# A change to a kernel

A Trainium2 kernel in raw Bass. Each change is traced through the code before it is run; then its result is given, and at the end why.

## The inputs

From the reference program:

~~~python
D_MODEL = 1024
BATCH = 1
SEQ = 256
DEPTH = 1
A_HEADS = 8
A_KV_HEADS = 2
A_HEAD_DIM = 64
IDX_HEADS = 8
IDX_DIM = 64
TOPK_MAX = 256
B_HEADS = 8
B_HEAD_DIM = 64
A_WIDTH = A_HEADS * A_HEAD_DIM
B_WIDTH = B_HEADS * B_HEAD_DIM
MIX_WIDTH = A_WIDTH + B_WIDTH
A_KV_WIDTH = A_KV_HEADS * A_HEAD_DIM
IDX_Q_WIDTH = IDX_HEADS * IDX_DIM
IN_SPLITS = (A_WIDTH, A_KV_WIDTH, A_KV_WIDTH, IDX_Q_WIDTH, IDX_DIM, IDX_HEADS,
             B_WIDTH, B_WIDTH, B_WIDTH, B_HEADS)
IN_COLS = sum(IN_SPLITS)
Q_BLOCK = 128
N_GROUPS = 4
EXPERTS_PER_GROUP = 8
N_EXPERTS = N_GROUPS * EXPERTS_PER_GROUP
TOPK_EXPERT = 2
D_FF_EXPERT = D_MODEL // 4
N_MOD = 6
EPS = 1e-6
HG_HEADS = 4
HG_KDIM = 128
HG_VDIM = 128
HG_WIDTH = HG_HEADS * HG_KDIM
CHUNK = 32
LRU_WIDTH = 512
LRU_BLOCKS = 8
LRU_BLOCK_DIM = LRU_WIDTH // LRU_BLOCKS
CONV_WIDTH = 4
LRU_C = 8.0
D_MIX = HG_WIDTH + LRU_WIDTH
D_IN = 4 * HG_WIDTH + 2 * LRU_WIDTH
D_FF = -(-8 * D_MODEL // (3 * 256)) * 256
def setup_inputs(seed=0):
    out = dict(first_inputs(seed))
    for name, value in second_inputs(seed + 1).items():
        if name != "x":
            out[name + "_2"] = value
    return out
def setup_inputs(seed=0):
    import zlib
    import numpy as np
    out = dict(_drawn_inputs(seed))
    spreads = {}
    factors = {'g_mix': 2.753,
     'g_out_a': 8.0,
     'g_out_b': 8.0,
     'g_ffn': 7.174,
     'b_group': 8.0,
     'b_router': 8.0,
     'g_final': 15.637,
     'mix_norm_w_2': 3.579,
     'hg_norm_w_2': 24.143,
     'lru_ba_2': 55.975,
     'lru_bx_2': 40.81,
     'ffn_norm_w_2': 13.013,
     'final_norm_w_2': 7.468,
     'conv_b_2': 5.985}
    for name, (base, spread) in spreads.items():
        noise = np.random.default_rng([zlib.crc32(name.encode()), seed]).standard_normal(out[name].shape)
        drawn = base * np.exp(spread * noise) if base else spread * noise
        out[name] = __import__('jax').numpy.asarray(drawn.astype(out[name].dtype))
    for name, factor in factors.items():
        out[name] = (out[name] * factor).astype(out[name].dtype)
    return out
~~~

## The kernel

This version passes the check below. Parts that the changes do not touch are left out, as marked.

~~~python
from contextlib import ExitStack
import concourse.bass as bass
from concourse import mybir
F32 = mybir.dt.float32
I32 = mybir.dt.int32
U32 = mybir.dt.uint32
ALU = mybir.AluOpType
ACT = mybir.ActivationFunctionType
AX = mybir.AxisListType
ENG = mybir.EngineType
P = 128
L = 256
BLK = L // P
D = 1024
KT = D // P
EPS = 1e-6
HEADS = 8
# ... lines 18 to 22 left out
GROUPS, PER_GROUP = 4, 8
EXPERTS = GROUPS * PER_GROUP
FE = 256
PAIRS = 2 * L
WIN = 64
WINDOWS = L // WIN
COLS = PAIRS + WIN
# ... lines 30 to 38 left out
BIG = 3.0e38
SLOTS = 4
# ... lines 41 to 52 left out
LATE = ([("expert", e, 3) for e in range(EXPERTS)]
        + [("in2", 0, 1), ("in2", 1, 2), ("in2", 2, 1), ("in2", 3, 2)]
        + [("out2", c, 1) for c in range(2)] + [("ffn", c, 2) for c in range(FFN_N)]
# ... lines 56 to 63 stand in the diff
         + [(kind, c, dmas, n % SLOTS) for n, (kind, c, dmas) in enumerate(LATE)])
SLOT, ARRIVED = {}, {}
_counts = [0] * SLOTS
for _kind, _c, _dmas, _slot in ORDER:
    _counts[_slot] += 16 * _dmas
    SLOT[_kind, _c], ARRIVED[_kind, _c] = _slot, _counts[_slot]
assert EXPERTS % SLOTS == 0
PA_ROWS = {}
PB_ROWS = {}
# ... lines 73 to 81 left out
N_CONST, N_PAR_A, N_PAR, N_WR = 10, 5, 16, 5
# ... lines 83 to 89 left out
def build(nc, x, c, w_ada, b_ada, g_mix, w_in, b_forget, g_out_a, g_out_b, w_out, g_ffn, w_group,
# ... lines 91 to 93 left out
    with ExitStack() as ctx:
        def sb(name, shape, dt=F32):
            return ctx.enter_context(nc.sbuf_tensor(name, shape, dt))
        def sem(name):
            return ctx.enter_context(nc.semaphore(name))
        ring = sb("ring", [P, SLOTS, SLOT_F])
        xT = sb("xT", [P, KT, L])
        hT = sb("hT", [P, KT, L])
        sq = sb("sq", [P, KT, L])
        mixT = sb("mixT", [P, KT, L])
        tok = sb("tok", [P, BLK, D])
        ident = sb("ident", [P, P])
        ones = sb("ones", [P, P])
# ... lines 107 to 109 left out
        mod = sb("mod", [P, 48])
        gains = sb("gains", [P, 2, KT])
        silu_c = sb("silu_c", [P, KT])
        rstd = sb("rstd", [P, 2, L])
        small = sb("small", [P, 64])
        arena = sb("arena", [P, 15760])
        wins_i = sb("wins_i", [1, WINDOWS, EXPERTS + SLOTS], I32)
        flag_i = sb("flag_i", [1, 1], I32)
        idx_u = sb("idx_u", [P, 2, BLK, 8], U32)
        def cut(at, *shape):
            n = 1
            for s in shape:
                n *= s
            v = arena[:, at:at + n]
            if len(shape) == 2:
                v = v.rearrange("p (a b) -> p a b", b=shape[1])
            if len(shape) == 3:
                v = v.rearrange("p (a b c) -> p a b c", b=shape[1], c=shape[2])
            return v
# ... lines 129 to 151 left out
        head_row = cut(11648, HEADS, P)
# ... lines 153 to 161 left out
        xsT = cut(0, KT, COLS)
        xw = cut(4608, 2 * KT, 2 * WIN).rearrange("p (u k) n -> p u k n", u=2)
        y_sb = cut(6656, D)
        act_g = cut(7680, FE)
        act_e = cut(7936, FE)
        put = cut(8192, 2 * BLK, 2, WIN).rearrange("p (u b) h r -> p u b h r", u=2)
        turned = cut(10240, 2, 512)
        rank = cut(11264, BLK, EXPERTS + 2)
        w_all = cut(11332, BLK, EXPERTS + 2)
        pick = cut(9216, BLK, PAIRS)
        col_no = cut(13600, PAIRS)
# ... lines 173 to 180 stand in the diff
        k_ = cut(2048, HG, L)
# ... lines 182 to 200 left out
        tokf = tok[:].rearrange("p b d -> p (b d)")
# ... lines 202 to 215 left out
        def state(ch):
            return tokf[:, (ch - 1) * 512:ch * 512] if ch <= 4 else sqf[:, (ch - 5) * 512:(ch - 4) * 512]
        def piece(at, *shape):
            n = 1
            for v in shape:
                n *= v
# ... lines 222 to 230 stand in the diff
        counts = piece(304, EXPERTS)
# ... lines 232 to 241 stand in the diff
        w_top = piece(494, 2, BLK)
        wins_f = piece(498, EXPERTS)
        most = piece(530, 1)
        lb = small[:, 0:4]
        one_lb = small[:, 4:8]
# ... lines 247 to 255 left out
        tok_std = small[:, 38:40]
        ps = ctx.enter_context(nc.psum_tensor("ps", [P, 8, 512], F32))
        arrived = [sem(f"arrived{i}") for i in range(SLOTS)]
        chunk_used = sem("chunk_used")
# ... lines 260 to 266 left out
        x_there, par_a_there, par_there, wr_there, lru_there = sem("x_there"), sem("par_a_there"), sem("par_there"), sem("wr_there"), sem("lru_there")
        consts_ready = sem("consts_ready")
        pool_step, dve_step, act_step = sem("pool_step"), sem("dve_step"), sem("act_step")
# ... lines 270 to 280 stand in the diff
        forget_abs, forget_ln, log_f_ready = sem("forget_abs"), sem("forget_ln"), sem("log_f_ready")
        cum_done, cum_taken = sem("cum_done"), sem("cum_taken")
        logits_done, logits_taken, logits_ready = sem("logits_done"), sem("logits_taken"), sem("logits_ready")
        probs_ready, diag_ready = sem("probs_ready"), sem("diag_ready")
# ... lines 285 to 291 stand in the diff
        gather_done, gather_taken_a, gather_taken_v = sem("gather_done"), sem("gather_taken_a"), sem("gather_taken_v")
        ki_moved, k_moved = sem("ki_moved"), sem("k_moved")
        pad_ready = sem("pad_ready")
        windows_copied, rows_found = sem("windows_copied"), sem("rows_found")
        gate_up_used = sem("gate_up_used")
        gu_done, silu_done, act_ready = sem("gu_done"), sem("silu_done"), sem("act_ready")
        turn_done, turn_taken, y_taken_a, y_taken_v = sem("turn_done"), sem("turn_taken"), sem("y_taken_a"), sem("y_taken_v")
# ... lines 299 to 451 left out
        def _(pool):
# ... lines 453 to 481 left out
                      allow_small_or_imprecise_dtypes=True).then_inc(consts_ready, 1)
# ... lines 483 to 498 stand in the diff
                for odd in range(2):
# ... lines 500 to 503 left out
        def _(pe):
            def chunk_there(kind, c):
                pe.wait_ge(arrived[SLOT[kind, c]], ARRIVED[kind, c])
            def sum_squares(i, bank, col=0, tiles=range(KT), n=L):
                for k in tiles:
                    last = pe.matmul(ps[:, bank, col:col + n], lhsT=ones[:], rhs=sq[:, k, :],
                                     start=k == tiles[0], stop=k == tiles[-1])
                last.then_inc(ssq_ready, 1)
# ... lines 512 to 573 left out
            def ada_cols(c):
                n, at = ada_width(c) // 2 // P, ada_columns(c)[0]
# ... lines 576 to 581 stand in the diff
            def bank_of_unit():
# ... lines 583 to 767 left out
            def out_a(m):
                w = weights("out", m // 4, KT, 512)
                for k in range(4):
                    last = pe.matmul(ps[:, 4 + m // 2, (m % 2) * L:(m % 2 + 1) * L],
                                     lhsT=w[:, k, (m % 4) * P:(m % 4 + 1) * P], rhs=mixT[:, k, :],
                                     start=m % 2 == 0 and k == 0, stop=k == 3, skip_group_check=True)
                last.then_inc(mo_done, 1)
# ... lines 775 to 790 left out
            def out_part(kind, ch, half, tiles, last_of=None):
                w = weights(kind, ch, KT, 512)
                for m in tiles:
# ... lines 794 to 798 left out
                    if last_of is not None:
                        last.then_inc(mo_done, 1)
                        if m == tiles[-1]:
                            pe.wait_ge(mo_done, last_of)
                            pe.sem_inc(chunk_used, 1)
            pe.wait_ge(std_ready, STD["b"])
            for k in range(4):
                pe.wait_ge(pv_taken, 2 * k + 10)
# ... lines 807 to 853 stand in the diff
                        gu_w, _ = expert_weights(e0 + h)
                        last = pe.matmul(ps[WIN * h:WIN * (h + 1), 0, :].rearrange("p (g n) -> p g n", g=2),
                                         lhsT=xw[:, u, k, WIN * h:WIN * (h + 1)], rhs=gu_w[:, :, k, :],
                                         start=k == 0, stop=k == KT - 1)
                return last
            def turn(u):
                for b in range(BLK):
                    pe.transpose(ps[:, 1, FE + b * P:FE + (b + 1) * P], put[:, u, b].rearrange("p h r -> p (h r)"),
                                 ident[:])
                for f in range(2):
                    last = pe.transpose(ps[:, 1, f * P:(f + 1) * P], act_e[:, f * P:(f + 1) * P], ident[:])
                return last
            def down(e0, u):
                for half in range(2):
                    for k in range(2):
                        for h in range(2):
                            _, dn = expert_weights(e0 + h)
                            at = k * P + WIN * h
                            last = pe.matmul(ps[WIN * h:WIN * (h + 1), 2 + half, :], lhsT=turned[:, u, at:at + WIN],
                                             rhs=dn[:, k, half * 512:(half + 1) * 512], start=k == 0, stop=k == 1)
                return last
            def combine(u, tiles):
                for j in tiles:
# ... lines 877 to 911 stand in the diff
                        with pe.Fori(0, WINDOWS) as w:
                            n = i * (2 * WINDOWS) + w + u * WINDOWS
                            for h in range(2):
                                pe.wait_ge(arrived[e0 + h], i * 48 + ARRIVED["expert", e0 + h])
                            pe.wait_ge(windows_copied, n + 1)
                            gate_up(e0, 0).then_inc(gu_done, 1)
                            pe.wait_ge(act_ready, n + 2)
                            turn(0).then_inc(turn_done, 1)
                            pe.wait_ge(turn_taken, n + 1)
# ... lines 921 to 1106 left out
        def _(act):
# ... lines 1108 to 1119 left out
            def squares(i, src, ready, first, second):
                for half, n in ((0, first), (1, second)):
                    act.wait_ge(ready, n)
                    act.activation(sq[:, 4 * half:4 * half + 4, :], src[:, 4 * half:4 * half + 4, :], ACT.Square
                                   ).then_inc(sq_ready[i], 1)
            def std_of(i, n, bank=6, parts=1):
                act.wait_ge(ssq_ready, SSQ[i])
                act.activation(rstd[:].rearrange("p a t -> p (a t)")[:, 0:parts * L], ps[:, bank, 0:parts * L],
                               ACT.Sqrt, scale=1.0 / n, bias=EPS).then_inc(std_ready, 1)
            def add_shift(i, shift):
                for k in range(KT):
                    act.wait_ge(scaled[i], k + 1)
                    act.activation(hT[:, k, :], hT[:, k, :], ACT.Identity, bias=mod[:, shift + k:shift + k + 1]
                                   ).then_inc(h_ready[i], 1)
# ... lines 1134 to 1150 left out
            for k in (0, 1, 4, 5):
                act.activation(hT[:, k, :], ps[:, 4 + k // 2, (k % 2) * L:(k % 2 + 1) * L], ACT.Identity, bias=mod[:, k:k + 1],
                               scale=gains[:, 0, k:k + 1]).then_inc(h0_a, 1)
# ... lines 1154 to 1169 left out
            def take_row(c):
                act.wait_ge(ada_rows_done, c + 2)
                act.activation(row[:, 0:ada_width(c) // 2], ps[:, 7, 0:ada_width(c) // 2], ACT.Copy).then_inc(row_taken, 1)
# ... lines 1173 to 1177 left out
            load_par_b(("conv_w", conv_w_2[0].rearrange("w n -> (w n)")), ("conv_b", conv_b_2[0]), ("lru_ba", lru_ba_2[0]))
# ... lines 1179 to 1185 stand in the diff
            take(qI[:, 1, :], whole)
# ... lines 1187 to 1206 left out
            def softmax(p):
                for half in range(2):
# ... lines 1209 to 1212 left out
                    act.activation(prob[:, half, 0:P], logit[:, half, 0:P], ACT.Exp,
                                   bias=neg_max[:, n, 0:1], accum_out=p_sum[:, n, 0:1]).then_inc(act_step, 1)
# ... lines 1215 to 1263 left out
            mixed(6)
# ... lines 1265 to 1293 stand in the diff
                act.wait_ge(gu_done, n + 1)
                if y_sem is chunk_used:
                    act.sem_inc(gate_up_used, 1)
                act.wait_ge(act_ready, n + 1)
                act.activation(act_g, ps[:, 0, 0:FE], ACT.Silu).then_inc(silu_done, 1)
                act.wait_ge(turn_done, n + 1)
                act.activation(turned[:, u, :], ps[:, 1, :], ACT.Copy).then_inc(turn_taken, 1)
# ... lines 1301 to 1414 left out
        def _(ve):
            step = Count()
            def own(k=1):
                ve.wait_ge(dve_step, step.up(k))
            def rstd_of(i, parts=1):
                ve.wait_ge(std_ready, STD[i])
                r = rstd[:].rearrange("p a t -> p (a t)")[:, 0:parts * L]
                ve.reciprocal(r, r).then_inc(dve_step, 1)
                own()
            def scale(i, dst, gain):
                for k in range(KT):
                    ve.scalar_tensor_tensor(dst[:, k, :], xT[:, k, :], gain[:, k:k + 1], rstd[:, 0, :],
                                            ALU.mult, ALU.mult).then_inc(scaled[i], 1)
# ... lines 1428 to 1460 left out
            def ada_steps(c):
                w, part = weights("ada", c, KT, ada_width(c)), ada_part(c)
                ve.wait_ge(arrived[SLOT["ada", c]], ARRIVED["ada", c])
# ... lines 1464 to 1469 left out
                                            ).then_inc(ada_part_ready if k == DVE_K - 1 else dve_step, 1)
# ... lines 1471 to 1476 stand in the diff
            ve.wait_ge(par_tr, 2)
# ... lines 1478 to 1602 left out
            ve.wait_ge(std_ready, STD["a"])
            ve.reciprocal(rstd[:, 0, :], rstd[:, 0, :]).then_inc(dve_step, 1)
            own()
            for i in range(4):
                ve.wait_ge(mo_done, 2 * i + 2)
                ve.tensor_tensor(out_tmp[:, i % 2], ps[:, 4 + i, :].rearrange("p (k t) -> p k t", k=2),
                                 rstd[:, 0, :].unsqueeze(1).broadcast_to([P, 2, L]), ALU.mult).then_inc(dve_step, 1)
                own()
# ... lines 1611 to 1675 stand in the diff
            ve.tensor_tensor(prod, R_one, place.rearrange("p b e -> p (b e)").unsqueeze(1).broadcast_to(
                [P, 2, BLK * EXPERTS]), ALU.mult).then_inc(dve_step, 1)
            own()
            ve.tensor_reduce(cols.rearrange("p c b -> p (c b)"), prod.rearrange("p c (b e) -> p (c b) e", b=BLK),
                             AX.X, ALU.add).then_inc(dve_step, 1)
            own()
            for b in range(BLK):
                if b:
                    ve.wait_ge(pick_ready, b)
                ve.tensor_scalar(tmp_cols, col_no, cols[:, 1, b:b + 1], None, ALU.is_equal).then_inc(dve_step, 1)
                own()
                ve.scalar_tensor_tensor(pick[:, b, :], col_no, cols[:, 0, b:b + 1], tmp_cols, ALU.is_equal, ALU.add
                                        ).then_inc(pick_ready, 1)
            for w in range(WINDOWS):
# ... lines 1690 to 1697 stand in the diff
            own()
            ve.reciprocal(w_top[:, 0, :], w_top[:, 0, :]).then_inc(dve_step, 1)
            own()
            ve.tensor_tensor(w_top[:, 1, :], w_top[:, 0, :], e_diff, ALU.mult).then_inc(dve_step, 1)
# ... lines 1702 to 1705 left out
            for ch in range(2):
                for b in range(BLK):
                    ve.scalar_tensor_tensor(w_all[:, b, 0:EXPERTS], R_one[:, ch, b * EXPERTS:(b + 1) * EXPERTS],
# ... lines 1709 to 1728 stand in the diff
            def result():
                ve.tensor_copy(y_sb[:, 512:1024], ps[:, 3, :]).then_inc(y_taken_v, 1)
            def load(lo, n):
# ... lines 1732 to 1744 stand in the diff
                        gated(i * 2 + u)
                        windows(i * 2 + (u + 1), 1 - u, starts[2 * u:2 * u + 2], i * SLOTS + (2 * u + 2), None)
                        ve.wait_ge(chunk_used, i * SLOTS + (2 * u + 2))
                        result()
            with ve.Else():
# ... lines 1750 to 1756 stand in the diff
            for j in range(KT):
                ve.wait_ge(comb_done, j // 2 + 1)
                ve.scalar_tensor_tensor(xT[:, j, :], ps[:, 4 + j // 2, (j % 2) * L:(j % 2 + 1) * L], mod[:, 40 + j:41 + j], xT[:, j, :], ALU.mult,
                                        ALU.add).then_inc(comb_taken, 1)
            for k in range(KT):
                if k % 4 == 0:
                    ve.wait_ge(sq_ready[2], k // 4 + 1)
# ... lines 1764 to 1945 left out
~~~

## The check

Each version is built for the chip and then run in the instruction-level simulator with its race detector on. The run must end, and the outputs must be finite and agree with the reference within bounds. A version can fail by a data race, a semaphore race, a deadlock, NaN or inf, wrong values, a read of memory that it has not written, or a refusal by the build. The simulator fills memory that was never written with NaN and refuses most reads of bytes that still belong to an earlier tile.

## Change 1, to the kernel above

~~~diff
--- before.py
+++ after.py
@@ -56,8 +56,10 @@
         + [("down", c, 1) for c in range(DOWN_N)])
 NUMBER = {(kind, c): n for n, (kind, c, _) in enumerate(LATE)}
 ADA0_OWN = (3, 4, 6)
-STD = {"tok": 1, "b": 2, "a": 3, 1: 4, 3: 5, 2: 6, 4: 7, 6: 8}
-SSQ = {"b": 1, "a": 2, 1: 3, 3: 4, 2: 5, 4: 6, 6: 7}
+STD = {"tok": 1, "b": 2, "a": 3, 3: 4, 2: 5, 4: 6, 6: 7}
+SSQ = {"b": 1, "a": 2, 3: 3, 2: 4, 4: 5, 6: 6}
+GROUP_COLS = 8
+ROUTE_COLS = GROUP_COLS + EXPERTS
 ORDER = ([("ada0", 0, 3, 0), ("ada0", 5, 1, 1), ("ada0", 7, 1, 2), ("in", 0, 1, 3), ("ada", 0, 1, 0), ("in", 1, 1, 1), ("in", 2, 2, 2), ("ada", 1, 1, 0), ("in", 3, 2, 3),
           ("ada", 2, 1, 1), ("ada", 3, 1, 0), ("in", 4, 1, 2), ("ada", 4, 1, 1), ("ada", 5, 1, 0),
           ("out", 0, 1, 1), ("out", 1, 1, 3)]
@@ -173,8 +175,8 @@
         strict = cut(14112, P)
         tmp_cols = cut(14240, PAIRS)
         route = cut(14752, 624)
-        wr = sb("wr", [P, KT, GROUPS + EXPERTS])
-        brow = sb("brow", [1, 8 + GROUPS + EXPERTS])
+        wr = sb("wr", [P, KT, ROUTE_COLS])
+        brow = sb("brow", [1, 8 + ROUTE_COLS])
         n1k = HG * L
         raw_q = cut(0, HG, L)
         f_ = cut(1024, HG, L)
@@ -222,9 +224,10 @@
             v = route[:, at:at + n]
             return v.rearrange("p (a b) -> p a b", b=shape[1]) if len(shape) == 2 else (
                 v.rearrange("p (a b c) -> p a b c", b=shape[1], c=shape[2]) if len(shape) == 3 else v)
-        g8 = piece(0, BLK, 8)
         g_top = piece(16, BLK, 8)
-        e_log = piece(32, BLK, EXPERTS)
+        lg_all = piece(532, BLK, ROUTE_COLS)
+        g8 = lg_all[:, :, 0:GROUP_COLS]
+        e_log = lg_all[:, :, GROUP_COLS:ROUTE_COLS]
         e_top = piece(96, BLK, 8)
         R_one = piece(112, 2, BLK * EXPERTS)
         R_chosen = piece(240, BLK, EXPERTS)
@@ -232,10 +235,16 @@
         upto = piece(336, EXPERTS)
         starts_f = piece(368, EXPERTS)
         place = piece(400, BLK, EXPERTS)
-        g_one = piece(464, BLK, GROUPS)
+        g_exp = piece(464, BLK, GROUPS)
         g_pen = piece(472, BLK, GROUPS)
         cols = piece(480, 2, BLK)
         e_idx = piece(484, BLK, 2)
+        c_tok = cut(12960, ROUTE_COLS)
+        p16 = cut(12928, 16)
+        shift_q = small[:, 52:60]
+        shift_rows = tokf[0:KT, 1920:2048]
+        shift_part = tokf[:, 1920:2048]
+        raw_rows = rstd[:, 1, :]
         g_idx = piece(488, BLK)
         g_sum = piece(490, BLK)
         e_diff = piece(492, BLK)
@@ -270,11 +279,11 @@
         par_tr, par_taken = sem("par_tr"), sem("par_taken")
         xT_tr, xT_ready = sem("xT_tr"), sem("xT_ready")
         silu_c_ready, ada_done, mod_ready = sem("silu_c_ready"), sem("ada_done"), sem("mod_ready")
-        sq_ready = {i: sem(f"sq_ready{i}") for i in (1, 2, 3, 4, 6)}
+        sq_ready = {i: sem(f"sq_ready{i}") for i in (2, 4, 6)}
         ssq_ready = sem("ssq_ready")
         std_ready = sem("std_ready")
-        scaled = {i: sem(f"scaled{i}") for i in range(1, 6)}
-        h_ready = {1: sem("h_ready1")}
+        scaled = {i: sem(f"scaled{i}") for i in range(2, 6)}
+        z_ready, raw_taken, raw_turned, tok_scale = sem("z_ready"), sem("raw_taken"), sem("raw_turned"), sem("tok_scale")
         tile_ready, tile_taken = sem("tile_ready"), sem("tile_taken")
         dots_ready, dots_taken = sem("dots_ready"), sem("dots_taken")
         score_raw, sel_ready = sem("score_raw"), sem("sel_ready")
@@ -285,7 +294,7 @@
         pt_done, pt_taken, pv_done, pv_taken = sem("pt_done"), sem("pt_taken"), sem("pv_done"), sem("pv_taken")
         mix_ready = sem("mix_ready")
         mo_done, mo_taken = sem("mo_done"), sem("mo_taken")
-        route_done, gate_max, gate_exp = sem("route_done"), sem("gate_max"), sem("gate_exp")
+        route_done, gate_max = sem("route_done"), sem("gate_max")
         top_diff, top_exp = sem("top_diff"), sem("top_exp")
         htr_done, htr_taken_a = sem("htr_done"), sem("htr_taken_a")
         choice_ready, rank_done, pick_ready, windows_ready = sem("choice_ready"), sem("rank_done"), sem("pick_ready"), sem("windows_ready")
@@ -483,16 +492,17 @@
             pool.iota(col_no[:], [[1, PAIRS]], base=0, channel_multiplier=0,
                       allow_small_or_imprecise_dtypes=True).then_inc(consts_ready, 1)
             pool.wait_ge(tile_ready, 1)
+            pool.memset(wr[:, :, GROUPS:GROUP_COLS], 0.0).then_inc(pad_ready, 1)
             pool.dma_start(wr[:, :, 0:GROUPS], w_group[0].rearrange("(k p) g -> p k g", p=P)).then_inc(wr_there, 16)
             for g in range(GROUPS):
-                pool.dma_start(wr[:, :, GROUPS + PER_GROUP * g:GROUPS + PER_GROUP * (g + 1)],
+                pool.dma_start(wr[:, :, GROUP_COLS + PER_GROUP * g:GROUP_COLS + PER_GROUP * (g + 1)],
                                w_router[0, g].rearrange("(k p) e -> p k e", p=P)).then_inc(wr_there, 16)
-            pool.wait_ge(mo_taken, KT)
-            pool.memset(xsT[:, :, PAIRS:COLS], 0.0).then_inc(pad_ready, 1)
-            pool.memset(y_sb, 0.0).then_inc(pad_ready, 1)
-            pool.memset(turned[:, 1, :], 0.0).then_inc(pad_ready, 1)
+            pool.wait_ge(mo_taken, 1)
             pool.memset(rank, 0.0).then_inc(pad_ready, 1)
             pool.memset(w_all, 0.0).then_inc(pad_ready, 1)
+            pool.memset(turned[:, 1, 0:8], 0.0).then_inc(pad_ready, 1)
+            pool.memset(xsT[:, :, PAIRS:COLS], 0.0).then_inc(pad_ready, 1)
+            pool.wait_ge(gather_done, KT)
             pool.memset(gate_w[:], 0.0).then_inc(pool_step, 1)
             pool.wait_ge(pool_step, step.up())
             for g, w in enumerate((lru_wa_2, lru_wx_2)):
@@ -576,6 +586,17 @@
                 pe.wait_ge(row_taken, c + 3)
                 for i in range(n):
                     last = pe.matmul(ps[:, 7, at.start + i:at.stop:n], lhsT=row[:, i * P:(i + 1) * P], rhs=both_halves,
+                                     start=True, stop=True)
+                if c == 3:
+                    pe.wait_ge(wr_there, 16 * N_WR)
+                    pe.wait_ge(pad_ready, 1)
+                    pe.transpose(ps[0:KT, 7, 0:P], mod[:, 24:32], ident[:])
+                    for k in range(KT):
+                        last = pe.matmul(ps[0:1, 7, P:P + ROUTE_COLS], lhsT=mod[:, 24 + k:25 + k], rhs=wr[:, k, :],
+                                         start=k == 0, stop=k == KT - 1)
+                if c == 4:
+                    pe.matmul(ps[:, 7, 0:P], lhsT=head_row[0:KT].rearrange("p h c -> p (h c)")[:, 0:HEADS * P:KT], rhs=shift_rows, start=True, stop=True)
+                    last = pe.matmul(ps[:, 7, P:P + ROUTE_COLS], lhsT=ones[0:1, :], rhs=brow[0:1, 8:8 + ROUTE_COLS],
                                      start=True, stop=True)
                 last.then_inc(ada_done, 1)
             unit = Count()
@@ -807,47 +828,48 @@
                 last = pe.matmul(ps[:, 7, 0:L], lhsT=ones[:], rhs=sq[:, k, :], start=k == 0, stop=k == 3)
             last.then_inc(ssq_ready, 1)
             pe.wait_ge(pt_taken, 16)
-            for m in range(KT):
-                if m == 6:
+            def route_part(i):
+                pe.wait_ge(z_ready, 3 * i + 3)
+                for k in (2 * i, 2 * i + 1):
+                    pe.matmul(ps[0:ROUTE_COLS, 4, 0:L], lhsT=wr[:, k, :], rhs=hT[:, k, :], start=k == 0,
+                              stop=k == KT - 1)
+                    last = pe.matmul(ps[64:P, 4, 0:L], lhsT=ones[:, 0:64], rhs=sq[:, k, :], start=k == 0,
+                                     stop=k == KT - 1)
+                if i == 3:
+                    last.then_inc(route_done, 1)
+                for k in (2 * i, 2 * i + 1):
+                    for b in range(BLK):
+                        last = pe.transpose(ps[:, 2 * (k // 4) + b, (k % 4) * P:(k % 4 + 1) * P],
+                                            hT[:, k, b * P:(b + 1) * P], ident[:])
+                if i % 2:
+                    last.then_inc(htr_done, 1)
+            for i in range(4):
+                if i == 3:
                     pe.wait_ge(std_ready, STD["a"])
-                out_a(m)
-            pe.wait_ge(sq_ready[1], 2)
-            sum_squares(1, 6)
-            pe.wait_ge(wr_there, 16 * N_WR)
-            pe.wait_ge(h_ready[1], KT)
-            nr = GROUPS + EXPERTS
-            for b in range(BLK):
-                for k in range(KT):
-                    pe.matmul(ps[:, 4, b * nr:(b + 1) * nr], lhsT=hT[:, k, b * P:(b + 1) * P], rhs=wr[:, k, :],
-                              start=k == 0, stop=False)
-                last = pe.matmul(ps[:, 4, b * nr:(b + 1) * nr], lhsT=ones[0:1, :], rhs=brow[0:1, 8:8 + nr],
-                                 start=False, stop=True)
-            last.then_inc(route_done, 1)
-            pe.wait_ge(mo_taken, KT)
-            for i in range(4):
-                b, half = divmod(i, 2)
-                for k in range(4):
-                    last = pe.transpose(ps[:, i, k * P:(k + 1) * P], hT[:, 4 * half + k, b * P:(b + 1) * P], ident[:])
-                last.then_inc(htr_done, 1)
+                out_a(2 * i)
+                out_a(2 * i + 1)
+                if i:
+                    route_part(i - 1)
+            route_part(3)
+            pe.wait_ge(raw_taken, 2)
+            for b in range(BLK):
+                last = pe.transpose(ps[:, 5, b * 65:b * 65 + 65], raw_rows[0:65, b * P:(b + 1) * P], ident[0:65, 0:65])
+            last.then_inc(raw_turned, 1)
             pe.wait_ge(choice_ready, 1)
-            pe.matmul(ps[:, 5, 0:32], lhsT=strict[:], rhs=R_chosen[:, 0, :], start=True, stop=True)
-            pe.matmul(ps[:, 5, 32:64], lhsT=ones[:], rhs=R_chosen[:, 0, :], start=True, stop=False)
-            pe.matmul(ps[:, 5, 32:64], lhsT=strict[:], rhs=R_chosen[:, 1, :], start=False, stop=True)
-            pe.matmul(ps[:, 5, 64:96], lhsT=ones[:], rhs=R_chosen[:, 0, :], start=True, stop=False)
-            pe.matmul(ps[:, 5, 64:96], lhsT=ones[:], rhs=R_chosen[:, 1, :], start=False,
-                      stop=True).then_inc(rank_done, 1)
-            pe.wait_ge(pick_ready, BLK)
+            chosen = R_chosen.rearrange("p b e -> p (b e)")
+            first = R_chosen[:, 0, :].unsqueeze(1).broadcast_to([P, 2, EXPERTS])
+            pe.matmul(ps[:, 6, 0:64], lhsT=strict[:], rhs=chosen, start=True, stop=False, skip_group_check=True)
+            pe.matmul(ps[:, 6, 32:96], lhsT=ones[:], rhs=first, start=False, stop=False, skip_group_check=True)
+            pe.matmul(ps[:, 6, 64:96], lhsT=ones[:], rhs=R_chosen[:, 1, :], start=False, stop=True,
+                      skip_group_check=True).then_inc(rank_done, 1)
             pe.wait_ge(htr_taken_a, 4)
-            for j in range(KT):
-                if j >= 4:
-                    if j % 2 == 0:
-                        pe.wait_ge(gather_taken_a, (j - 4) // 2 + 1)
-                    else:
-                        pe.wait_ge(gather_taken_v, (j - 4) // 2 + 1)
-                for b in range(BLK):
-                    last = pe.matmul(ps[:, j % 4, :], lhsT=tok[:, b, j * P:(j + 1) * P], rhs=pick[:, b, :],
+            for b in range(BLK):
+                pe.wait_ge(pick_ready, b + 1)
+                for j in range(KT):
+                    last = pe.matmul(ps[:, j, :], lhsT=tok[:, b, j * P:(j + 1) * P], rhs=pick[:, b, :],
                                      start=b == 0, stop=b == BLK - 1)
-                last.then_inc(gather_done, 1)
+                    if b == BLK - 1:
+                        last.then_inc(gather_done, 1)
             def gate_up(e0, u):
                 for k in range(KT):
                     for h in range(2):
@@ -877,35 +899,51 @@
                     last = pe.matmul(ps[:, 4 + j // 2, (j % 2) * L:(j % 2 + 1) * L], lhsT=y_sb[:, j * P:(j + 1) * P],
                                      rhs=turned[:, u, FE:FE + L], start=False, stop=False, skip_group_check=True)
                 return last
-            pe.wait_ge(gather_taken_a, 4)
-            pe.wait_ge(gather_taken_v, 4)
+            def clear_banks():
+                pe.wait_ge(gather_taken_a, 4)
+                pe.wait_ge(gather_taken_v, 4)
+                for j in range(4):
+                    pe.matmul(ps[:, 4 + j, 0:8], lhsT=ones[:], rhs=turned[:, 1, 0:8], start=True, stop=False,
+                              skip_group_check=True)
+            def weights_there(e0, round_):
+                for h in range(2):
+                    pe.wait_ge(arrived[e0 + h], round_ * 48 + ARRIVED["expert", e0 + h])
+            def next_pair(n, u, round_):
+                e0 = 2 * u
+                pe.wait_ge(windows_copied, n + 1)
+                weights_there(e0, round_)
+                gate_up(e0, u).then_inc(gu_done, 1)
+                pe.wait_ge(y_taken_a, n + 1)
+                pe.wait_ge(y_taken_v, n + 1)
+                combine(1 - u, range(0, 5))
+                pe.wait_ge(act_ready, n + 2)
+                turn(u).then_inc(turn_done, 1)
+                combine(1 - u, range(5, KT))
+                pe.wait_ge(turn_taken, n + 1)
+                down(e0, u).then_inc(chunk_used, 2)
+            pe.wait_ge(windows_ready, 2)
             pe.wait_ge(pad_ready, 5)
-            pe.wait_ge(windows_ready, 2)
-            for j in range(4):
-                pe.matmul(ps[:, 4 + j, :], lhsT=ones[:], rhs=turned[:, 1, :], start=True, stop=False,
-                          skip_group_check=True)
             too_many = pe.value_load(flag_i[0:1, 0:1], min_val=0, max_val=1)
             with pe.If(too_many < 1):
-                with pe.Fori(0, EXPERTS // SLOTS) as i:
-                    for u in range(2):
-                        e0, n = 2 * u, i * 2 + u
-                        pe.wait_ge(windows_copied, n + 1)
-                        for h in range(2):
-                            pe.wait_ge(arrived[e0 + h], i * 48 + ARRIVED["expert", e0 + h])
-                        gate_up(e0, u).then_inc(gu_done, 1)
-                        pe.wait_ge(y_taken_a, n + 1)
-                        pe.wait_ge(y_taken_v, n + 1)
-                        combine(1 - u, range(0, 5))
-                        pe.wait_ge(act_ready, n + 2)
-                        turn(u).then_inc(turn_done, 1)
-                        combine(1 - u, range(5, KT))
-                        pe.wait_ge(turn_taken, n + 1)
-                        down(e0, u).then_inc(chunk_used, 2)
+                pe.wait_ge(gather_taken_a, 4)
+                pe.wait_ge(windows_copied, 1)
+                weights_there(0, 0)
+                gate_up(0, 0).then_inc(gu_done, 1)
+                clear_banks()
+                pe.wait_ge(act_ready, 2)
+                turn(0).then_inc(turn_done, 1)
+                pe.wait_ge(turn_taken, 1)
+                down(0, 0).then_inc(chunk_used, 2)
+                with pe.Fori(0, EXPERTS // SLOTS - 1) as i:
+                    next_pair(i * 2 + 1, 1, i)
+                    next_pair(i * 2 + 2, 0, i + 1)
+                next_pair(EXPERTS // 2 - 1, 1, EXPERTS // SLOTS - 1)
                 pe.wait_ge(y_taken_a, EXPERTS // 2 + 1)
                 pe.wait_ge(y_taken_v, EXPERTS // 2 + 1)
                 for bank in range(4):
                     combine(1, (2 * bank, 2 * bank + 1)).then_inc(comb_done, 1)
             with pe.Else():
+                clear_banks()
                 with pe.Fori(0, EXPERTS // SLOTS) as i:
                     for u in range(2):
                         e0 = 2 * u
@@ -1179,7 +1217,7 @@
             take(qI[:, 3, :], whole)
             load_par_b(("lru_bx", lru_bx_2[0]), ("lru_a", lru_a_2[0]))
             act.dma_start(brow[0:1, 8:8 + GROUPS], b_group).then_inc(par_there, 16)
-            act.dma_start(brow[0:1, 8 + GROUPS:8 + GROUPS + EXPERTS], b_router.rearrange("o g e -> o (g e)")
+            act.dma_start(brow[0:1, 8 + GROUP_COLS:8 + ROUTE_COLS], b_router.rearrange("o g e -> o (g e)")
                           ).then_inc(par_there, 16)
             take(qI[:, 0, :], whole)
             relu_dots(2, 0)
@@ -1265,29 +1303,37 @@
             turned_probs(7)
             mixed(7)
             group_std(1, 0)
-            squares(1, xT, mo_taken, 4, 8)
-            std_of(1, D)
             act.wait_ge(mod_ready, ADA_N + 2)
-            add_shift(1, 24)
             for i in range(4):
-                b, half = divmod(i, 2)
-                act.wait_ge(htr_done, i + 1)
+                for k in (2 * i, 2 * i + 1):
+                    act.wait_ge(mo_taken, k + 1)
+                    act.activation(hT[:, k, :], xT[:, k, :], ACT.Copy, scale=gains[:, 1, k:k + 1]).then_inc(z_ready, 1)
+                act.activation(sq[:, 2 * i:2 * i + 2, :], xT[:, 2 * i:2 * i + 2, :], ACT.Square).then_inc(z_ready, 1)
+            act.wait_ge(route_done, 1)
+            act.activation(raw_rows[64:65, :], ps[64:65, 4, 0:L], ACT.Sqrt, scale=1.0 / D, bias=EPS).then_inc(raw_taken, 1)
+            act.wait_ge(tok_scale, 1)
+            for i in range(4):
+                half, b = divmod(i, 2)
+                act.wait_ge(htr_done, half + 1)
                 act.activation(tok[:, b, :].rearrange("t (j p) -> t j p", j=KT)[:, :, 64 * half:64 * half + 64],
-                               ps[:, i, :].rearrange("t (p j) -> t j p", j=KT), ACT.Copy).then_inc(htr_taken_a, 1)
+                               ps[:, i, :].rearrange("t (p j) -> t j p", j=KT), ACT.Copy, scale=tok_std[:, b:b + 1]
+                               ).then_inc(htr_taken_a, 1)
             act.wait_ge(gate_max, 1)
             for b in range(BLK):
-                act.activation(g_pen[:, b, :], g8[:, b, 0:GROUPS], ACT.Exp, bias=w_top[:, 0, b:b + 1],
-                               accum_out=g_sum[:, b:b + 1]).then_inc(gate_exp, 1)
+                act.activation(g_exp[:, b, :], g8[:, b, 0:GROUPS], ACT.Exp, bias=w_top[:, 0, b:b + 1],
+                               accum_out=g_sum[:, b:b + 1]).then_inc(act_step, 1)
             act.wait_ge(top_diff, 1)
             act.activation(e_diff, e_diff, ACT.Exp).then_inc(top_exp, 1)
-            for j in range(0, KT, 2):
-                act.wait_ge(gather_done, j + 1)
-                act.activation(xsT[:, j, 0:PAIRS], ps[:, j % 4, :], ACT.Copy).then_inc(gather_taken_a, 1)
             act.wait_ge(lru_par, 2)
             act.activation(t8, t8, ACT.Exp).then_inc(lru_par_a, 1)
             act.activation(t4, t4, ACT.Exp).then_inc(lru_par_a, 1)
             act.wait_ge(lru_par_a, 2)
             act.activation(t4, t4, ACT.Ln, bias=1.0).then_inc(lru_par_a, 1)
+            act.activation(g_exp, g_exp, ACT.Silu).then_inc(act_step, 1)
+            for j in range(0, KT, 2):
+                act.wait_ge(gather_done, j + 1)
+                act.activation(xsT[:, j, 0:PAIRS], ps[:, j, :], ACT.Identity, bias=shift_q[:, j:j + 1]
+                               ).then_inc(gather_taken_a, 1)
             act.wait_ge(windows_ready, 2)
             too_many = act.value_load(flag_i[0:1, 0:1], min_val=0, max_val=1)
             def pair_act(n, u, y_sem, y_count):
@@ -1471,6 +1517,25 @@
             def add_bias(c):
                 at, m = ada_columns(c)
                 ve.wait_ge(ada_done, c + 2)
+                if c == 3:
+                    ve.wait_ge(par_there, 16 * N_PAR)
+                    ve.memset(brow[0:1, 8 + GROUPS:8 + GROUP_COLS], 0.0).then_inc(dve_step, 1)
+                    own()
+                    ve.tensor_tensor(brow[0:1, 8:8 + ROUTE_COLS], ps[0:1, 7, P:P + ROUTE_COLS], brow[0:1, 8:8 + ROUTE_COLS],
+                                     ALU.add).then_inc(dve_step, 1)
+                    ve.tensor_copy(shift_rows, ps[0:KT, 7, 0:P]).then_inc(dve_step, 1)
+                    ve.tensor_reduce(p16, ident[:].rearrange("p (k a) -> p a k", a=16), AX.X, ALU.add).then_inc(dve_step, 1)
+                    own(3)
+                if c == 4:
+                    ve.tensor_copy(c_tok, ps[:, 7, P:P + ROUTE_COLS]).then_inc(dve_step, 1)
+                    ve.tensor_tensor(shift_part.rearrange("p (a j) -> p a j", j=KT),
+                                     ps[:, 7, 0:P].rearrange("p (a j) -> p a j", j=KT),
+                                     p16.unsqueeze(2).broadcast_to([P, 16, KT]), ALU.mult).then_inc(dve_step, 1)
+                    own(2)
+                    ve.memset(c_tok[:, GROUPS:GROUP_COLS], -BIG).then_inc(dve_step, 1)
+                    ve.tensor_reduce(shift_q, shift_part.rearrange("p (a j) -> p j a", j=KT), AX.X, ALU.add
+                                     ).then_inc(dve_step, 1)
+                    own(2)
                 ve.tensor_tensor(mod[:, m], ps[:, 7, at], parA[:, b_lo + m.start:b_lo + m.stop], ALU.add
                                  ).then_inc(mod_ready, 1)
             ada_steps(0)
@@ -1611,65 +1676,57 @@
                 for m in (2 * i, 2 * i + 1):
                     ve.scalar_tensor_tensor(xT[:, m, :], out_tmp[:, i % 2, m % 2, :], mod[:, 16 + m:17 + m], xT[:, m, :],
                                             ALU.mult, ALU.add).then_inc(mo_taken, 1)
-            rstd_of(1)
-            scale(1, hT, gains[:, 1, :])
-            nr = GROUPS + EXPERTS
-            ve.memset(g8, -BIG).then_inc(dve_step, 1)
-            own()
             ve.wait_ge(route_done, 1)
-            logit_r = ps[:, 4, 0:BLK * nr].rearrange("p (b n) -> p b n", b=BLK)
-            ve.tensor_copy(g8[:, :, 0:GROUPS], logit_r[:, :, 0:GROUPS]).then_inc(dve_step, 1)
-            ve.tensor_copy(e_log, logit_r[:, :, GROUPS:nr]).then_inc(dve_step, 1)
+            ve.tensor_copy(raw_rows[0:ROUTE_COLS, :], ps[0:ROUTE_COLS, 4, 0:L]).then_inc(raw_taken, 1)
+            ve.wait_ge(raw_turned, 1)
+            by_token = ps[:, 5, 0:BLK * 65].rearrange("p (b n) -> p b n", b=BLK)
+            ve.reciprocal(tok_std, by_token[:, :, 64]).then_inc(tok_scale, 1)
+            ve.wait_ge(tok_scale, 1)
+            for b in range(BLK):
+                ve.scalar_tensor_tensor(lg_all[:, b, :], by_token[:, b, 0:ROUTE_COLS], tok_std[:, b:b + 1], c_tok, ALU.mult,
+                                        ALU.add).then_inc(dve_step, 1)
             own(2)
             for b in range(BLK):
                 ve.max(g_top[:, b, :], g8[:, b, :]).then_inc(dve_step, 1)
             own(2)
+            for b in range(BLK):
+                ve.max_index(idx_u[:, 0, b, :], g_top[:, b, :], g8[:, b, :]).then_inc(dve_step, 1)
             ve.tensor_scalar(w_top[:, 0, :], g_top[:, :, 0], -1.0, None, ALU.mult).then_inc(gate_max, 1)
-            for b in range(BLK):
-                ve.max_index(idx_u[:, 0, b, :], g_top[:, b, :], g8[:, b, :]).then_inc(dve_step, 1)
             own(2)
             ve.tensor_copy(g_idx, idx_u[:, 0, :, 0]).then_inc(dve_step, 1)
             own()
             for b in range(BLK):
-                ve.tensor_scalar(g_one[:, b, :], col_no[:, 0:GROUPS], g_idx[:, b:b + 1], None, ALU.is_equal
+                ve.tensor_scalar(g_pen[:, b, :], col_no[:, 0:GROUPS], g_idx[:, b:b + 1], -BIG, ALU.not_equal, ALU.mult
                                  ).then_inc(dve_step, 1)
             own(2)
-            ve.wait_ge(gate_exp, 2)
-            ve.tensor_scalar(g_pen, g_one, -1.0, BIG, ALU.add, ALU.mult).then_inc(dve_step, 1)
-            one = g_one.rearrange("p b g -> p (b g)").unsqueeze(2).broadcast_to([P, BLK * GROUPS, PER_GROUP])
-            pen = g_pen.rearrange("p b g -> p (b g)").unsqueeze(2).broadcast_to([P, BLK * GROUPS, PER_GROUP])
-            e_3d = e_log.rearrange("p b (g e) -> p (b g) e", g=GROUPS)
-            ve.tensor_tensor(e_3d, e_3d, one, ALU.mult).then_inc(dve_step, 1)
+            for b in range(BLK):
+                e_3d = e_log[:, b, :].rearrange("p (g e) -> p g e", g=GROUPS)
+                ve.tensor_tensor(e_3d, e_3d, g_pen[:, b, :].unsqueeze(2).broadcast_to([P, GROUPS, PER_GROUP]), ALU.add
+                                 ).then_inc(dve_step, 1)
             own(2)
-            ve.tensor_tensor(e_3d, e_3d, pen, ALU.add).then_inc(dve_step, 1)
-            own()
             for b in range(BLK):
                 ve.max(e_top[:, b, :], e_log[:, b, :]).then_inc(dve_step, 1)
             own(2)
+            for b in range(BLK):
+                ve.max_index(idx_u[:, 1, b, :], e_top[:, b, :], e_log[:, b, :]).then_inc(dve_step, 1)
             ve.tensor_tensor(e_diff, e_top[:, :, 1], e_top[:, :, 0], ALU.subtract).then_inc(top_diff, 1)
-            for b in range(BLK):
-                ve.max_index(idx_u[:, 1, b, :], e_top[:, b, :], e_log[:, b, :]).then_inc(dve_step, 1)
             own(2)
             ve.tensor_copy(e_idx, idx_u[:, 1, :, 0:2]).then_inc(dve_step, 1)
             own()
+            shape = [P, BLK, EXPERTS]
             for ch in range(2):
-                for b in range(BLK):
-                    ve.tensor_scalar(R_one[:, ch, b * EXPERTS:(b + 1) * EXPERTS], col_no[:, 0:EXPERTS],
-                                     e_idx[:, b, ch:ch + 1], None, ALU.is_equal).then_inc(dve_step, 1)
-            own(4)
+                ve.tensor_tensor(R_one[:, ch, :].rearrange("p (b e) -> p b e", b=BLK),
+                                 col_no[:, 0:EXPERTS].unsqueeze(1).broadcast_to(shape),
+                                 e_idx[:, :, ch].unsqueeze(2).broadcast_to(shape), ALU.is_equal).then_inc(dve_step, 1)
+            own(2)
             ve.tensor_tensor(R_chosen.rearrange("p b e -> p (b e)"), R_one[:, 0, :], R_one[:, 1, :], ALU.add
                              ).then_inc(choice_ready, 1)
             ve.wait_ge(rank_done, 1)
-            ve.wait_ge(pad_ready, 5)
-            ve.tensor_copy(rank[:, :, 0:EXPERTS], ps[:, 5, 0:64].rearrange("p (b e) -> p b e", b=BLK)
-                           ).then_inc(dve_step, 1)
-            ve.tensor_copy(counts, ps[:, 5, 64:96]).then_inc(dve_step, 1)
-            own(2)
-            ve.tensor_tensor_scan(upto, ones[:, 0:EXPERTS], counts, 0.0, ALU.mult, ALU.add).then_inc(dve_step, 1)
-            own()
-            ve.tensor_tensor(starts_f, upto, counts, ALU.subtract).then_inc(dve_step, 1)
-            own()
-            ve.tensor_tensor(place, ps[:, 5, 0:64].rearrange("p (b e) -> p b e", b=BLK),
+            ve.tensor_tensor_scan(upto, ones[:, 0:EXPERTS], ps[:, 6, 64:96], 0.0, ALU.mult, ALU.add).then_inc(dve_step, 1)
+            own()
+            ve.tensor_tensor(starts_f, upto, ps[:, 6, 64:96], ALU.subtract).then_inc(dve_step, 1)
+            own()
+            ve.tensor_tensor(place, ps[:, 6, 0:64].rearrange("p (b e) -> p b e", b=BLK),
                              starts_f.unsqueeze(1).broadcast_to([P, BLK, EXPERTS]), ALU.add).then_inc(dve_step, 1)
             own()
             prod = tmp_cols[:, 0:2 * BLK * EXPERTS].rearrange("p (c n) -> p c n", c=2)
@@ -1690,8 +1747,11 @@
                 ve.tensor_scalar(wins_i[0:1, w, 0:EXPERTS], starts_f[0:1, :], float(w * WIN), float(PAIRS), ALU.add, ALU.min
                                  ).then_inc(dve_step, 1)
             ve.memset(wins_i[0:1, :, EXPERTS:], 0).then_inc(dve_step, 1)
-            ve.tensor_reduce(most, counts, AX.X, ALU.max).then_inc(dve_step, 1)
-            own(WINDOWS + 2)
+            ve.tensor_reduce(most, ps[:, 6, 64:96], AX.X, ALU.max).then_inc(dve_step, 1)
+            ve.wait_ge(pad_ready, 5)
+            ve.tensor_copy(rank[:, :, 0:EXPERTS], ps[:, 6, 0:64].rearrange("p (b e) -> p b e", b=BLK)
+                           ).then_inc(dve_step, 1)
+            own(WINDOWS + 3)
             ve.tensor_scalar(flag_i[0:1, 0:1], most[0:1, :], float(WIN), None, ALU.is_gt).then_inc(windows_ready, 2)
             ve.wait_ge(top_exp, 1)
             ve.scalar_tensor_tensor(w_top[:, 0, :], e_diff, 1.0, g_sum, ALU.add, ALU.mult).then_inc(dve_step, 1)
@@ -1709,20 +1769,22 @@
                                             w_top[:, ch, b:b + 1], w_all[:, b, 0:EXPERTS], ALU.mult, ALU.add
                                             ).then_inc(dve_step, 1)
                 own(2)
-            for j in range(1, KT, 2):
-                ve.wait_ge(gather_done, j + 1)
-                ve.tensor_copy(xsT[:, j, 0:PAIRS], ps[:, j % 4, :]).then_inc(gather_taken_v, 1)
-            def windows(n, u, starts, e, w):
-                for h in range(2):
-                    ve.tensor_copy(xw[:, u, :, h * WIN:(h + 1) * WIN], xsT[:, :, bass.ds(starts[h], WIN)])
+            def put_rows(n, u, e, w):
                 shape = [P, BLK, 2, WIN]
                 rows = (col_no[:, 0:WIN] if w is None else col_no[:, bass.ds(w * WIN, WIN)])
                 ve.tensor_tensor(put[:, u], rows.unsqueeze(1).unsqueeze(1).broadcast_to(shape),
                                  rank[:, :, bass.ds(e, 2)].unsqueeze(3).broadcast_to(shape), ALU.is_equal
                                  ).then_inc(rows_found, 1)
                 ve.wait_ge(rows_found, n + 1)
-                ve.tensor_tensor(put[:, u], put[:, u], w_all[:, :, bass.ds(e, 2)].unsqueeze(3).broadcast_to(shape),
-                                 ALU.mult).then_inc(windows_copied, 1)
+                return ve.tensor_tensor(put[:, u], put[:, u],
+                                        w_all[:, :, bass.ds(e, 2)].unsqueeze(3).broadcast_to(shape), ALU.mult)
+            def copies(u, starts):
+                for h in range(2):
+                    i = ve.tensor_copy(xw[:, u, :, h * WIN:(h + 1) * WIN], xsT[:, :, bass.ds(starts[h], WIN)])
+                return i
+            def windows(n, u, starts, e, w):
+                copies(u, starts)
+                put_rows(n, u, e, w).then_inc(windows_copied, 1)
             def gated(n):
                 ve.wait_ge(silu_done, n + 1)
                 ve.tensor_tensor(act_e, act_g, ps[:, 0, FE:2 * FE], ALU.mult).then_inc(act_ready, 1)
@@ -1732,13 +1794,20 @@
                 return nc.values_load_multi_w_load_instructions(
                     wins_i[:].rearrange("o w e -> o (w e)")[0:1, bass.ds(lo, n)], engines=(ENG.DVE,), min_val=0,
                     max_val=PAIRS)[1]
+            put_rows(0, 0, 0, None).then_inc(dve_step, 1)
+            too_many = ve.value_load(flag_i[0:1, 0:1], min_val=0, max_val=1)
+            starts = load(0, 2)
+            for j in range(1, KT, 2):
+                ve.wait_ge(gather_done, j + 1)
+                ve.tensor_scalar(xsT[:, j, 0:PAIRS], ps[:, j, :], shift_q[:, j:j + 1], None, ALU.add
+                                 ).then_inc(gather_taken_v, 1)
             ve.wait_ge(gather_taken_v, 4)
             ve.wait_ge(gather_taken_a, 4)
-            too_many = ve.value_load(flag_i[0:1, 0:1], min_val=0, max_val=1)
+            ve.wait_ge(pad_ready, 5)
             ve.sem_inc(y_taken_v, 1)
             ve.sem_inc(act_ready, 1)
             with ve.If(too_many < 1):
-                windows(0, 0, load(0, 2), 0, None)
+                copies(0, starts).then_inc(windows_copied, 1)
                 with ve.Fori(0, EXPERTS // SLOTS) as i:
                     starts = load(i * SLOTS + 2, SLOTS)
                     for u in range(2):
@@ -1750,7 +1819,7 @@
                 with ve.Fori(0, EXPERTS // 2) as i:
                     with ve.Fori(0, WINDOWS) as w:
                         n = i * WINDOWS + w
-                        windows(n, 0, load(w * (EXPERTS + SLOTS) + i * 2, 2), i * 2, w)
+                        windows(n + 1, 0, load(w * (EXPERTS + SLOTS) + i * 2, 2), i * 2, w)
                         gated(n)
                         ve.wait_ge(w_y_done, n + 1)
                         result()
~~~

### Trace

Step 1, the hunks in order.
- STD/SSQ drop key 1; GROUP_COLS = 8, ROUTE_COLS = 40.
- `wr` becomes [P, 8, 40], `brow` [1, 48].
- `lg_all` at route 532 (80 columns) now holds `g8` and `e_log`. `g_exp` replaces `g_one`. New: `c_tok`, `p16`, `shift_q`, `shift_rows`/`shift_part` in `tok`, `raw_rows` in `rstd`.
- Semaphores: `z_ready`, `raw_taken`, `raw_turned`, `tok_scale` added; `h_ready`, `gate_exp` removed.
- Pool: `wr` pad memset, memsets after `mo_taken` 1, `y_sb` memset dropped.
- PE `ada_cols`: extra bank 7 work at c = 3 and 4.
- PE: routing pipelined with `out_a` (bank 4), transposes to banks 0-3, turned logits in bank 5, ranks in bank 6, gather in banks 0-7.
- PE: `clear_banks`, peeled expert loop.
- ACT: z copies, scaled token copies, exps, biased gather copies.
- DVE: `add_bias` extras, new routing, ranks read directly from bank 6, split `windows`.

Step 2, shapes. `piece(532, 2, 40)` ends at 612, inside 624. `raw_rows` uses partitions 0-39 and 64; the transpose reads 0:65. Partitions 40-63 belong to `rstd[:, 1, :]`, whose earlier writer `group_std(0, 1)` would cover them; that call is left out. Only columns 0:40 and 64 of the result are read by the DVE.

Step 3, shift layout. Does `shift_q[q, j]` match token column j*128+q? The token copy sends feature 512*half + 8p + j to column j, p' = 64*half + p, so feature 8p'+j. If `head_row` flags row k for head k, the product gives shift[(q//16)*128 + c]; `p16` keeps a = q%16; the sum is shift[8q+j]. They agree. The fill of `head_row` is left out.

Step 4, DVE counts in `add_bias`. At c = 3: memset then own(); three increments then own(3). At c = 4: two then own(2), two then own(2). All balance. Whether the bank 7 columns `at` avoid 0:168 depends on `ada_columns`, left out.

Step 5, bank 4 in `route_part`. Has the DVE finished reading bank 4 when i = 0 writes it? `pe.wait_ge(z_ready, 3)` needs ACT copies after `mo_taken` 1 and 2, which the DVE increments after its bank 4 read into `out_tmp`. Yes. The logits group writes partitions 0-39 (quadrants 0, 1), the square sums 64-127 (quadrants 2, 3). The Trainium skill's PSUM page says the written-bits clear per bank and quadrant, so the two interleaved groups do not disturb each other.

Step 6, bank 4 later and bank 5. `route_done` increments on the last square sum; matmuls complete in order. ACT and DVE each raise `raw_taken` by 1 and PE waits for 2, so both sources have finished. ACT and DVE both read bank 4 after `route_done`, at partition 64 and at 0-39: different quadrants, hence no collision. Bank 5 was drained by `mo_taken` 4, implied by `z_ready` 12.

Step 7, ranks in bank 6. First matmul: start=True over 0:64. Second: 32:96, adding at 32:64 and overwriting at 64:96, whose bits are clear. Third adds `R_chosen[:, 1, :]` at 64:96. Columns 0:32 hold block 0 ranks, 32:64 block 1 ranks plus block 0 totals, 64:96 the totals. Arithmetic is right.

Step 8, who reads bank 6, and until when? `upto`, `starts_f` and `place` read it before any pick is written. But `counts` is no longer copied out, and two further reads stand after the pick loop: `ve.tensor_reduce(most, ps[:, 6, 64:96], AX.X, ALU.max)` and `ve.tensor_copy(rank[:, :, 0:EXPERTS], ps[:, 6, 0:64]...)`, the latter after `ve.wait_ge(pad_ready, 5)`.

Step 9, who writes bank 6 next? The gather: `ps[:, j, :]` with j = 0..7, so j = 6 writes the whole of bank 6 with start=True at b = 0. PE's waits after `rank_done` are `htr_taken_a` 4 and `pick_ready` 1. The DVE raises `pick_ready` to 1 after block 0's pick, with block 1's two pick operations, four `wins_i` writes, a memset, `most` and the rank copy still to issue. At b = 1 PE waits for `pick_ready` 2, again raised before those reads. `windows_ready`, raised after them, is waited on by PE only after the whole gather.

Step 10, does anything else order them? `htr_taken_a` comes from ACT copies that depend on `tok_scale`, not on the late reads. `pad_ready` comes from the pool, which waits on `mo_taken` 1 for the first five. The DVE does not wait on `gather_done` until after `windows_ready`. No path runs from the late reads to PE's j = 6 matmul, nor back. Before the change the gather used `j % 4`, banks 0-3, while ranks stood in bank 5; widening to eight banks opened the overlap. The access is all 128 partitions of one bank, read by one engine and written by another: unordered on every schedule, and a collision where they coincide.

Step 11, other gather banks. Banks 0-3 close by `htr_taken_a` 4; bank 4 by `raw_taken` 2; bank 5's last read precedes `choice_ready`; bank 7 closes by `mo_taken` 8.

Step 12, `clear_banks`. It writes only columns 0:8 with zeros, but start=True clears the bank's bits, so the first `combine` overwrites elsewhere and adds to zero at 0:8. It waits for both gather counts at 4. In the peeled path `gate_up(0, 0)` touches bank 0 after `gather_taken_a` 4 and `windows_copied` 1; the DVE raises the latter after `gather_taken_v` 4. Peeled n: 0, then 1..14 in seven trips, then 15, matching 16 pairs. No fault.

Step 13, `own(WINDOWS + 3)`: 4 + memset + `most` + rank = 7, balanced. No circular wait appears: the late rank copy needs pool memsets that need only `mo_taken` 1.

Step 14, weighing. Left-out places (`at` columns, the arena span of `out_tmp` against the earlier memsets, `small` 52:60) decide nothing here. The printed lines themselves leave PE's bank 6 gather write unordered with the DVE's `most` and `rank` reads. Stale or overwritten counts could also give wrong values, but the race detector should meet the unordered pair first. The forecast is a data race on PSUM bank 6.

Verdict before the run: it fails with a data race (chance of passing: 4 in 100).

### Result

The version failed with a data race.

~~~text
PsumBankConflict: PSUM bank conflict (core 0): DVE READ(ps) and the earlier PE WRITE(ps) both use PSUM bank 6, partitions 0-31, and nothing orders them: the earlier instruction is PE instruction #616 and engine DVE is only synchronized with PE instructions through #609.
Prior Instruction I-1054 :  PE Matmult out=[dt.float32@ps_set+3072:[[4096, 128], [1, 512]]] in=[dt.float32@arena_set+9216:[[15760, 128], [1, 512]], dt.float32@tok_set+768:[[2048, 128], [1, 128]]] start_tensor_calc=True stop_tensor_calc=False tile_size=(128, 128) tile_position=(0, 0) 
Current Instruction I-3610 : DVE TensorReduce out=[dt.float32@arena_set+15282:[[15760, 128], [1, 1]]] in=[dt.float32@ps_set+3136:[[4096, 128], [1, 32]]] op=AluOpType.max axis=AxisListType.X  update:S[dve_step]++1
~~~

## Trying a fix

Steps 8 to 10 found it: the current instruction is the DVE's `most` reduction, the earlier one PE #616, the j = 6 gather in bank 6. `rank` shares the fault. Both reads must precede `pick_ready`. Separately, the new `put_rows` increment of `dve_step` lacks its `own()`.

~~~diff
--- before.py
+++ after.py
@@ -1729,5 +1729,9 @@
             ve.tensor_tensor(place, ps[:, 6, 0:64].rearrange("p (b e) -> p b e", b=BLK),
                              starts_f.unsqueeze(1).broadcast_to([P, BLK, EXPERTS]), ALU.add).then_inc(dve_step, 1)
-            own()
+            ve.tensor_reduce(most, ps[:, 6, 64:96], AX.X, ALU.max).then_inc(dve_step, 1)
+            ve.wait_ge(pad_ready, 5)
+            ve.tensor_copy(rank[:, :, 0:EXPERTS], ps[:, 6, 0:64].rearrange("p (b e) -> p b e", b=BLK)
+                           ).then_inc(dve_step, 1)
+            own(3)
             prod = tmp_cols[:, 0:2 * BLK * EXPERTS].rearrange("p (c n) -> p c n", c=2)
             ve.tensor_tensor(prod, R_one, place.rearrange("p b e -> p (b e)").unsqueeze(1).broadcast_to(
@@ -1748,9 +1752,5 @@
                                  ).then_inc(dve_step, 1)
             ve.memset(wins_i[0:1, :, EXPERTS:], 0).then_inc(dve_step, 1)
-            ve.tensor_reduce(most, ps[:, 6, 64:96], AX.X, ALU.max).then_inc(dve_step, 1)
-            ve.wait_ge(pad_ready, 5)
-            ve.tensor_copy(rank[:, :, 0:EXPERTS], ps[:, 6, 0:64].rearrange("p (b e) -> p b e", b=BLK)
-                           ).then_inc(dve_step, 1)
-            own(WINDOWS + 3)
+            own(WINDOWS + 1)
             ve.tensor_scalar(flag_i[0:1, 0:1], most[0:1, :], float(WIN), None, ALU.is_gt).then_inc(windows_ready, 2)
             ve.wait_ge(top_exp, 1)
@@ -1796,4 +1796,5 @@
                     max_val=PAIRS)[1]
             put_rows(0, 0, 0, None).then_inc(dve_step, 1)
+            own()
             too_many = ve.value_load(flag_i[0:1, 0:1], min_val=0, max_val=1)
             starts = load(0, 2)
~~~

Every DVE read of bank 6 now completes at `own(3)`, before either `pick_ready` increment that releases the gather. The counts balance: three increments there, five at `own(WINDOWS + 1)`, one after `put_rows`. The earlier wait on `pad_ready` needs only pool work behind `mo_taken` 1, so it closes no circle. The remaining risk is a fault in the expert loop or in left-out lines that the first stop hid. Chance of passing: 76 in 100.

The patched version passed the check.

The run confirms that the three edits together pass; the patched version was not run on a chip. Moving `most` and `rank` cures the fault, but both picks now wait for those reads and `pad_ready` 5, an overlap given up. A PE wait for `windows_ready` 2 before j = 6 would also order them, so the try's "Both reads must precede `pick_ready`" is too strict. The forecast's "only pool work behind `mo_taken` 1" is false: the first `pad_ready` increment follows `tile_ready` 1. The added `own()` was not tested alone.

## Why change 1 failed

The rule, from the message and the Trainium skill's PSUM page, is that two engines on one bank and quadrant must be ordered, even where they touch different columns. Before the change the ranks stood in bank 5 and the gather wrote banks 0-3. The DVE also copied `rank` and `counts` out before the picks, and `most` read the SBUF copy. The change did two things that meet here: it put the ranks in a bank that the widened gather writes, and it placed two PSUM reads after `pick_ready`. That page says a real collision raises an error and mostly gives the reader wrong data, so a chip is exposed when the accesses coincide (not run).

The trace in hindsight. Step 9 decided it, and step 10 correctly found no ordering path, but its "waits on `mo_taken` 1 for the first five" is false: the first `pad_ready` increment, on `wr`, follows `tile_ready` 1, and only the other four follow `mo_taken` 1. Step 13 repeats the slip with "need only `mo_taken` 1". Both conclusions stand.

The trace missed that the new `put_rows(0, 0, 0, None).then_inc(dve_step, 1)` has no `own()` behind it; the patched version adds one. No run shows what that omission alone does.

Steps 3, 4 and 14 left `head_row`, `at` and the arena spans open on unprinted lines. The patched version keeps those layouts and passes, which settles them for the simulator only.

To carry over. When a PSUM rotation is widened to more banks, list every access of another engine to the banks it newly covers, including reads placed after the semaphore increment that releases the writer. Check that each one that uses the bank's earlier contents is ordered before the first new write to its bank, by that increment or by another wait.
